# A change to a kernel

A Trainium2 kernel in Tile. Each change is traced through the code before it is run; then its result is given, and at the end why.

## The inputs

From the reference program:

~~~python
D_MODEL = 1024
BATCH = 1
SEQ = 512
DEPTH = 1
D_CONV = 1024
CONV_K = 31
D_RNN = 1280
LRU_HEADS = 16
LRU_BLOCK = D_RNN // LRU_HEADS
LRU_CONV_K = 4
LRU_C = 8.0
D_FF = ((int(math.ceil(8 * D_MODEL / 3)) + 255) // 256) * 256
IN_SPLITS = (2 * D_CONV, D_RNN, D_RNN, D_MODEL, D_MODEL)
D_IN = sum(IN_SPLITS)
EPS = 1e-6
D_FF_2 = 2816
N_MOD = 9
GLA_HEADS = 4
GLA_DK = D_MODEL // 2
GLA_DV = D_MODEL
GLA_HK = GLA_DK // GLA_HEADS
GLA_HV = GLA_DV // GLA_HEADS
GLA_RANK = 16
GLA_TAU = 16.0
GLA_CHUNK = 64
FOX_HEADS = 16
FOX_HD = D_MODEL // FOX_HEADS
FOX_W = FOX_HEADS * FOX_HD
Q_BLOCK = 128
SPLITS = (GLA_DK, GLA_DK, GLA_DV, GLA_RANK, GLA_DV, FOX_W, FOX_W, FOX_W, FOX_HEADS, D_MODEL, D_MODEL)
IN_COLS = 2 * GLA_DK + 2 * GLA_DV + GLA_RANK + 3 * FOX_W + FOX_HEADS + 2 * D_MODEL
_drawn_inputs = setup_inputs
def setup_inputs(seed=0):
    out = dict(first_inputs(seed))
    for name, value in second_inputs(seed + 1).items():
        if name != "x":
            out[name + "_2"] = value
    return out
def setup_inputs(seed=0):
    import zlib
    import numpy as np
    out = dict(_drawn_inputs(seed))
    spreads = {}
    factors = {'norm1_g': 4.742,
     'b_in': 2.683,
     'conv_dw_b': 10.443,
     'conv_ln_g': 28.54,
     'conv_ln_b': 29.64,
     'conv_b_out': 20.989,
     'lru_conv_b': 3.307,
     'lru_ba': 29.467,
     'lru_bx': 25.29,
     'norm2_g': 11.569,
     'norm_f_g': 2.668,
     'g_post_2': 3.064,
     'b_a_2': 4.912,
     'b_f_2': 52.408,
     'g_gla_2': 64.879,
     'w_pb_2': 4.3}
    for name, (base, spread) in spreads.items():
        noise = np.random.default_rng([zlib.crc32(name.encode()), seed]).standard_normal(out[name].shape)
        drawn = base * np.exp(spread * noise) if base else spread * noise
        out[name] = __import__('jax').numpy.asarray(drawn.astype(out[name].dtype))
    for name, factor in factors.items():
        out[name] = (out[name] * factor).astype(out[name].dtype)
    return out
~~~

## The kernel

This version passes the check below. Parts that the changes do not touch are left out, as marked.

~~~python
from collections import deque
from contextlib import ExitStack, nullcontext
import numpy as np
import concourse.bass as bass
import concourse.tile as tile
from concourse import mybir
from concourse.masks import make_identity
F32 = mybir.dt.float32
F32R = mybir.dt.float32r
BF16 = mybir.dt.bfloat16
U8 = mybir.dt.uint8
I32 = mybir.dt.int32
AF = mybir.ActivationFunctionType
ALU = mybir.AluOpType
AX = mybir.AxisListType
P = 128
T = 512
D = 1024
KT = D // P
NFF = 2816 // P
NRNN = 1280 // P
EPS = 1e-6
FULL = (0, T)
HALVES = ((0, T // 2), (T // 2, T))
_COLS = [
# ... lines 26 to 30 left out
COL = {}
# ... lines 32 to 35 left out
NCOL = _n
def lru_rows(m, k):
    return {m: (0, 0, 0), m - 1: (1, 0, 64), m + 1: (1, 64, 0)}[k]
def build(tc, I, O, dbg=None):
    nc = tc.nc
    ctx = ExitStack()
    PS = bass.MemoryType.PSUM
    cp = ctx.enter_context(tc.tile_pool(name="cp", bufs=1))
    wp = ctx.enter_context(tc.tile_pool(name="wp", bufs=1))
    sp = ctx.enter_context(tc.tile_pool(name="sp", bufs=1))
    ap = ctx.enter_context(tc.tile_pool(name="ap", bufs=1))
    pp = ctx.enter_context(tc.tile_pool(name="pp", bufs=1, space=PS))
    NA = 67
    NST, NHI, NLO = 5, 5, 5
    LA_D, LA_P = 4, 4
    NKEEP = {"w_mix_out": 3, "w_out": 3, "ffn_w2": 2}
    uid = [0]
    def nm(s):
        uid[0] += 1
        return f"{s}_{uid[0]}"
    def at(dt=F32, n="a"):
        return ap.tile([P, T], dt, tag="a", bufs=NA, name=nm(n))
    def small(w=4, n="s", dt=F32):
        return sp.tile([P, 8], dt, tag="s", bufs=24, name=nm(n))[:, :w]
    def pmm():
        return pp.tile([P, T], F32, tag="mm", bufs=3, name=nm("mm"))
    def pax():
        return pp.tile([P, T], F32, tag="ax", bufs=5, name=nm("ax"))
    act = nc.scalar.activation
    V = nc.vector
    G = nc.gpsimd
    mm = nc.tensor.matmul
    pcol = cp.tile([P, NCOL], F32, name="pcol")
    nc.scalar.dma_start(pcol, I["pcol"])
    def col(name, j=0, w=1):
        c = COL[name] + j
        return pcol[:, c:c + w]
    ident = cp.tile([P, P], F32, name="ident")
    make_identity(nc, ident)
    ones = cp.tile([P, P], F32, name="ones")
    G.memset(ones, 1.0)
    eps1 = cp.tile([P, 1], F32, name="eps1")
    G.memset(eps1, EPS)
    steps = []
    def add(units, fn, own=0.0, frac=1.0):
        us = sum(u[2] * u[3] / P * 0.647 * frac for u in units if u[0] == "w")
        steps.append((units, fn, us - own))
    def wunits(name, m, ktiles, cut):
        out, k = [], 0
        for c in cut:
            out.append(("w", I[name][m][:, k:k + c, :], c, P, (name, m, k)))
            k += c
        assert k == ktiles
        return out
    def split(src, hi, lo, eng=None):
        h = act(hi, src, AF.Copy)
        (eng or V).tensor_tensor(lo, src, hi, ALU.subtract)
        return h
    def mm3(out, whi, wlo, xh, xl, start, stop):
        mm(out, whi, xh, start=start, stop=False)
        mm(out, whi, xl, start=False, stop=False)
        mm(out, wlo, xh, start=False, stop=stop)
    def gemm(out, W, rhs, r=FULL, k0=0, K=None, M=P):
        K = len(rhs) if K is None else K
        k = k0
        for hi, lo, kc in W:
            for c in range(kc):
                h, l = rhs[k]
                mm3(out, hi[c][:, :M], lo[c][:, :M], h[:, r[0]:r[1]], l[:, r[0]:r[1]], k == 0, k == K - 1)
                k += 1
    bg = deque()
    credit = [0.0]
    NEXT = object()
    def later(us, fn):
        bg.append((us, fn))
    def runbg(us):
        credit[0] = min(credit[0] + us, 8.0)
        while bg and (bg[0] is NEXT or credit[0] >= 0.5 * bg[0][0]):
            it = bg.popleft()
            if it is NEXT:
                break
            credit[0] -= it[0]
            it[1]()
        if not bg:
            credit[0] = min(credit[0], 0.0)
    def flush(W=None):
        while bg:
            it = bg.popleft()
            if it is not NEXT:
                it[1]()
        credit[0] = 0.0
    deferred, now = [], [0]
    def defer(n, fn):
        deferred.append((now[0] + n, fn))
    def run_deferred(limit=None):
        due = [d for d in deferred if limit is None or d[0] <= limit]
        deferred[:] = [d for d in deferred if not (limit is None or d[0] <= limit)]
        for _, fn in due:
            fn()
    ones1 = ones[:, 0:1]
    def rstat(pc, accs, r):
        nt = (r[1] - r[0]) // P
        for i, acc in enumerate(accs):
            for j in range(nt):
                mm(pc[:, i * nt + j:i * nt + j + 1], acc[:, r[0] + P * j:r[0] + P * (j + 1)], ones1,
                   start=True, stop=True)
    def newton(y, t, a):
        V.tensor_tensor(t, y, y, ALU.mult)
        V.scalar_tensor_tensor(t, t, -0.5, a, ALU.mult, ALU.mult)
        V.scalar_tensor_tensor(y, t, 1.5, y, ALU.add, ALU.mult)
    def rsqrt(a, nt):
        y, t = small(nt), small(nt)
        V.tensor_scalar(t.bitcast(I32), a.bitcast(I32), 1, None, ALU.arith_shift_right)
        V.tensor_scalar(y.bitcast(I32), t.bitcast(I32), -1, 0x5F3759DF, ALU.mult, ALU.add)
        for _ in range(3):
            newton(y, t, a)
        return y
    def bcast(y, nt):
        return bcast2(diag(y, nt), nt)
    def diag(y, nt):
        dg = at(n="dg").rearrange("p (n t) -> p n t", t=P)[:, :nt]
        V.tensor_tensor(dg, ident.unsqueeze(1).to_broadcast([P, nt, P]),
                        y.unsqueeze(2).to_broadcast([P, nt, P]), ALU.mult)
        return dg
    def bcast2(dg, nt):
        R = pax()
        mm(R[:, :nt * P], ones, dg.rearrange("p n t -> p (n t)"), start=True, stop=True)
        return R[:, :nt * P]
    def rms_diag(acc, r, scale=1.0 / D, seed=False):
        nt = (r[1] - r[0]) // P
        pc = pax()
# ... lines 167 to 171 left out
        y, t = small(nt), small(nt)
        act(t, pc[:, :nt], AF.Sqrt, bias=eps1, scale=scale)
        V.reciprocal(y, t)
        newton(y, t, a)
        return diag(y, nt)
    def rms_rows(acc, r, scale=1.0 / D, seed=False):
        return bcast2(rms_diag(acc, r, scale, seed), (r[1] - r[0]) // P)
    def sumsq(acc, src, r, first, scale=1.0, eng=None):
        eng = eng or V
        if first:
            return act(acc[:, r[0]:r[1]], src, AF.Square, scale=scale)
        else:
            t = at(n="sq")
            s = act(t[:, r[0]:r[1]], src, AF.Square, scale=scale)
            eng.tensor_tensor(acc[:, r[0]:r[1]], acc[:, r[0]:r[1]], t[:, r[0]:r[1]], ALU.add)
            return s
    def pairs(n):
        return [(at(F32R, "hi"), at(F32R, "lo")) for _ in range(n)]
    def rs(t, r):
        return t[:, r[0]:r[1]]
    dcol = {}
    def derive(name, w, fn):
        t = cp.tile([P, w], F32, name="d_" + name)
        fn(t)
        dcol[name] = t
        return t
    def half(src, w):
        return lambda t: V.tensor_scalar(t, col(src, 0, w), 0.5, None, ALU.mult)
    def mk_brx(t):
        V.tensor_tensor(t, col("b_in", 16, 10), col("lru_conv_w", 0, 40).rearrange("p (j d) -> p j d", d=4)[:, :, 3],
                        ALU.mult)
        V.tensor_tensor(t, t, col("lru_conv_b", 0, 10), ALU.add)
    def mk_decay(t):
        lam = col("lru_lambda", 0, 10)
        e, w, w2, s = (cp.tile([P, 10], F32, name=nm("lam")) for _ in range(4))
        act(e, lam, AF.Abs)
        act(e, e, AF.Exp, scale=-1.0)
# ... lines 209 to 221 left out
    def derive_all():
        derive("hb_in", 52, half("b_in", 52))
        derive("hdw", 8 * 31, half("conv_dw_w", 8 * 31))
        derive("hba", 10, half("lru_ba", 10))
        derive("hbx", 10, half("lru_bx", 10))
        derive("brx", 10, mk_brx)
        derive("ndec", 10, mk_decay)
        derive("pdec", 10, lambda t: G.tensor_scalar(t, dcol["ndec"], -1.0, None, ALU.mult))
    mods = cp.tile([P, 72], F32, name="mods")
    crow = cp.tile([P, D], F32, name="crow")
    gp = cp.tile([P, 24], F32, name="gp")
    gq = cp.tile([P, 24], F32, name="gq")
    gfp = cp.tile([P, 8], F32, name="gfp")
    ada = {"n": 0}
    def ada_step():
        n = ada["n"]
        if n >= 72:
            return
        ada["n"] += 1
        def fn(W):
            w = W[0][:, 0]
            V.scalar_tensor_tensor(w, w, 1.0, crow, ALU.mult, ALU.mult, accum_out=mods[:, n:n + 1])
        add([("raw", I["w_ada"][n], 1, D)], fn, own=1.2)
    X = [at(n=f"x{m}") for m in range(KT)]
    H = {}
    def start(loads):
        loads(1)
        for m in range(KT):
            nc.sync.dma_start(X[m], I["x"][m])
            if m == 1:
                loads(2)
            if m == 5:
                loads(3)
    def start_tiles():
        H["xg"] = pairs(KT)
        acc = at(n="acc")
        last = H["w0"]
        for m in range(KT):
            h, l = H["xg"][m]
            g = col("norm1_g", m)
            with tc.issue_after(last):
                act(h, X[m], AF.Copy, scale=g)
            V.scalar_tensor_tensor(l, X[m], g, h, ALU.mult, ALU.subtract)
            last = sumsq(acc, X[m], FULL, m == 0).ins
            H["sq", m] = last
        derive_all()
        R = rms_rows(acc, FULL)
        H["R"] = at(n="R")
        H["R_last"] = act(H["R"], R, AF.Copy).ins
    def behind(hold):
        return tc.issue_after(H["h_last"]) if hold else nullcontext()
    late = []
    def norm_h(m0):
        def fn(W):
            if m0 == 0:
                nc.gpsimd.dma_start(crow, I["c_2"].partition_broadcast(P))
                H["h"] = pairs(KT)
            ts = []
            for m in (m0, m0 + 1):
                t = at(n="ht")
                V.scalar_tensor_tensor(t, X[m], col("norm1_g", m), H["R"], ALU.mult, ALU.mult)
                act(H["h"][m][0], t, AF.Copy)
                ts.append(t)
            for m in (m0, m0 + 1):
                h, l = H["h"][m]
                H["h_last"] = V.tensor_tensor(l, ts[m - m0], h, ALU.subtract).ins
            if m0 + 2 == KT:
                for f in late:
                    f()
                late[:] = [None]
        return fn
    def raw_z(W, t):
        ps = pmm()
        gemm(ps, W, H["xg"])
        V.tensor_tensor(t, ps, H["R"], ALU.mult)
        return t
    def delay(acc, u, d, w, b, first=False):
        if d == 0:
            act(acc, u, AF.Identity, bias=b, scale=w)
        elif first:
            V.memset(acc[:, 0:d], 0.0)
            act(acc[:, d:], u[:, :T - d], AF.Copy, scale=w)
        else:
            V.scalar_tensor_tensor(acc[:, d:], u[:, :T - d], w, acc[:, d:], ALU.mult, ALU.add)
    CV = [None] * KT
    EV = [None]
    def glu_step(m, raw=False):
        st = {}
        def fa(W):
            st["a"] = at(n="ga")
            if raw:
                pa = raw_z(W, st["a"])
            else:
                pa = pmm()
                gemm(pa, W, H["h"])
            EV[0] = act(st["a"], pa, AF.Identity, bias=col("b_in", m))
        def fg(W):
            u = at(n="th")
            if raw:
                pg = raw_z(W, u)
            else:
                pg = pmm()
                gemm(pg, W, H["h"])
            act(u, pg, AF.Tanh, bias=dcol["hb_in"][:, 8 + m:9 + m], scale=0.5)
            V.scalar_tensor_tensor(u, u, 1.0, st["a"], ALU.add, ALU.mult)
            cv = {}
            def taps(d0, d1):
                def f():
                    if d0 == 0:
                        cv["p"] = [pax(), pax()]
                    for d in range(d0, d1):
                        w = dcol["hdw"][:, m * 31 + 30 - d:m * 31 + 31 - d]
                        acc = cv["p"][d % 2]
                        delay(acc, u, d, w, col("conv_dw_b", m), first=d < 2)
                return f
            def total():
                CV[m] = at(n="cv")
                act(CV[m], cv["p"][0], AF.Copy)
                V.tensor_tensor(CV[m], CV[m], cv["p"][1], ALU.add)
            def convolve():
                taps(0, 2)()
                with behind(raw):
                    taps(2, 4)()
                for d in range(4, 31, 4):
                    later(0.72 * (min(31, d + 4) - d), taps(d, min(31, d + 4)))
                later(0.7, total)
                later(0.0, lambda: conv_sum(m))
            if raw:
                late.append(lambda: defer(2, convolve))
            else:
                defer(2, convolve)
        add(wunits("w_in", m, KT, [4, 4] if raw else [8]), fa, own=0.7 if raw else 0.0)
        add(wunits("w_in", 8 + m, KT, [8]), fg, own=1.4 if raw else 0.7)
    def conv_sum(m):
        if m == 1:
            H["cs"] = at(n="lnm")
            G.tensor_tensor(H["cs"], CV[0], CV[1], ALU.add)
        elif m > 1:
            G.tensor_tensor(H["cs"], H["cs"], CV[m], ALU.add)
    XB = [None] * NRNN
    XBP = [None] * NRNN
    XBN = [None] * NRNN
    def rx_step(j, raw=False):
        def fn(W):
            z, xb = at(n="rx"), at(n="xb")
            if raw:
                pz = raw_z(W, z)
                act(xb, pz, AF.Identity, bias=dcol["brx"][:, j:j + 1], scale=col("lru_conv_w", j * 4 + 3))
                EV[0] = act(z, pz, AF.Identity, bias=col("b_in", 16 + j))
                XB[j] = xb
                if late != [None]:
                    late.append(lambda: rest(z, xb, True))
                else:
                    rest(z, xb)
                return
            pz = pmm()
            gemm(pz, W, H["h"])
            act(z, pz, AF.Identity, bias=col("b_in", 16 + j))
            EV[0] = act(xb, pz, AF.Identity, bias=dcol["brx"][:, j:j + 1], scale=col("lru_conv_w", j * 4 + 3))
            XB[j] = xb
            rest(z, xb)
        def rest(z, xb, hold=False):
# ... lines 384 to 387 left out
            def parts():
                XBP[j] = (at(F32R, "xbh"), at(F32R, "xbl"))
                split(xb, *XBP[j])
            def sides(m):
                XBN[m] = (at(F32R, "xnh"), at(F32R, "xnl"))
# ... lines 393 to 402 left out
            for m in (j - 1, j) if j % 5 == 4 else (j - 1,) if j % 5 else ():
                defer(3, lambda m=m: sides(m))
        add(wunits("w_in", 16 + j, KT, [8]), fn, own=0.7 if raw else 2.9)
    GT = {}
    def gate_step(g, m):
        j = g * 5 + m
        def fn(W):
            (hi, lo, kc), = W
            for q, nmq in ((0, "hba"), (1, "hbx")):
                pg = pmm()
                mm3(pg, hi[2 * q], lo[2 * q], *XBP[j], True, False)
                mm3(pg, hi[2 * q + 1], lo[2 * q + 1], *XBN[j], False, True)
                th = at(n="gt")
                act(th, pg, AF.Tanh, bias=dcol[nmq][:, j:j + 1], scale=0.5)
                GT[q, j] = th
            r, ith = GT[0, j], GT[1, j]
            tt = at(n="tt")
            act(tt, r, AF.Tanh, bias=dcol["pdec"][:, j:j + 1], scale=dcol["pdec"][:, j:j + 1])
            act(r, r, AF.Exp, bias=dcol["ndec"][:, j:j + 1], scale=dcol["ndec"][:, j:j + 1])
            a2 = at(n="a2")
            GT[3, g] = act(a2, r, AF.Square)
            V.scalar_tensor_tensor(tt, a2, 1.0, tt, ALU.add, ALU.mult)
            V.scalar_tensor_tensor(XB[j], ith, 1.0, XB[j], ALU.add, ALU.mult)
            GT[2, j] = tt
        add([("w", I["lru_w"][j], 4, P)], fn, own=1.4)
    def scan_step(g):
        def fn(W):
            with tc.issue_after(EV[0].ins):
                for m in range(5):
                    j = g * 5 + m
                    act(GT[2, j], GT[2, j], AF.Sqrt, scale=0.25)
            for m in range(5):
                j = g * 5 + m
                V.tensor_tensor(XB[j], XB[j], GT[2, j], ALU.mult)
                V.tensor_tensor_scan(XB[j], GT[0, j], XB[j], 0.0, ALU.mult, ALU.add)
        add([], fn, own=9.4)
    HB = [None] * NRNN
    def rg_step(j):
        def fn(W):
            pz = pmm()
            gemm(pz, W, H["h"])
            ge = at(n="ge")
            EV[0] = act(ge, pz, AF.Gelu_apprx_tanh, bias=col("b_in", 26 + j))
            V.tensor_tensor(ge, ge, XB[j], ALU.mult)
            HB[j] = (at(F32R, "hbh"), at(F32R, "hbl"))
            split(ge, *HB[j])
        add(wunits("w_in", 26 + j, KT, [8]), fn, own=1.4)
    pool_steps = [0, 0]
    for it in ("g0 r0 r1 r2 r3 r4 g1 a0 r5 a1 g2 a2 r6 a3 g3 a4 r7 r8 s0 g4 r9 b0 g5 b1 g6 b2 g7 b3 b4 "
               "q0 q1 s1 q2 q3 q4 q5 q6 q7 q8 q9").split():
        n = int(it[1])
        if it in ("g0", "r0", "r1", "r2", "r3", "r4"):
            {"g": glu_step, "r": rx_step}[it[0]](n, raw=True)
            if it in ("r1", "r2", "r3"):
                for m in {"r1": (0, 2), "r2": (4,), "r3": (6,)}[it]:
                    add([], norm_h(m), own=2.9 + (12.0 if m == 6 else 0.0))
            if it == "r4":
                pool_steps[0] = len(steps)
            continue
        {"g": glu_step, "r": rx_step, "q": rg_step, "s": scan_step, "a": lambda m: gate_step(0, m),
         "b": lambda m: gate_step(1, m)}[it[0]](n)
    YB = [None] * KT
    def yb_step(m):
        st = {}
        def fz(W):
            pz = pmm()
            gemm(pz, W, H["h"])
            th = at(n="thb")
            act(th, pz, AF.Tanh, bias=dcol["hb_in"][:, 44 + m:45 + m], scale=0.5)
            st["th"] = th
        def fy(W):
            py = pmm()
            gemm(py, W, HB)
            V.scalar_tensor_tensor(st["th"], st["th"], 1.0, py, ALU.add, ALU.mult)
            YB[m] = st["th"]
        add(wunits("w_in", 44 + m, KT, [8]), fz)
        add(wunits("lru_w_out", m, NRNN, [5, 5]), fy, own=0.6)
        if m >= 8:
            ada_step()
    U2 = []
    def ln_mean():
        pc = pax()
        rstat(pc, [H["cs"]], FULL)
        y = small(4)
        V.tensor_scalar(y, pc[:, :4], 1.0 / D, None, ALU.mult)
        H["mean"] = bcast(y, 4)
        H["lnv"] = at(n="lnv")
    def ln_var(m):
        V.tensor_tensor(CV[m], CV[m], H["mean"], ALU.subtract)
        sumsq(H["lnv"], CV[m], FULL, m == 0)
    def ln_rstd():
        H["lnr"] = rms_rows(H["lnv"], FULL)
    def ln_out(m):
        V.tensor_tensor(CV[m], CV[m], H["lnr"], ALU.mult)
        s = act(CV[m], CV[m], AF.Silu, bias=col("conv_ln_b", m), scale=col("conv_ln_g", m))
        if m == 0:
            with tc.issue_after(s.ins):
                act(crow, crow, AF.Silu)
        U2.append((at(F32R, "u2h"), at(F32R, "u2l")))
        split(CV[m], *U2[m])
    def ln_push(W):
        later(0.9, ln_mean)
        for m in range(KT):
            later(1.4, lambda m=m: ln_var(m))
        later(3.0, ln_rstd)
        for m in range(KT):
            later(1.4, lambda m=m: ln_out(m))
    for m in range(KT):
        yb_step(m)
        if m == 0:
            add([], ln_push)
    M1, TA = [], [None] * KT
    def ga_step(m):
        def fn(W):
            pz = pmm()
            gemm(pz, W, H["h"])
            TA[m] = at(n="tha")
            act(TA[m], pz, AF.Tanh, bias=dcol["hb_in"][:, 36 + m:37 + m], scale=0.5)
        add(wunits("w_in", 36 + m, KT, [8]), fn)
    def ya_step(m):
        def fn(W):
            py = pmm()
            gemm(py, W, U2)
            y = at(n="ya")
            act(y, py, AF.Identity, bias=col("conv_b_out", m))
            V.scalar_tensor_tensor(y, TA[m], 1.0, y, ALU.add, ALU.mult)
            V.tensor_tensor(y, y, YB[m], ALU.add)
            hi, lo = at(F32R, "m1h"), at(F32R, "m1l")
            act(hi, y, AF.Copy, scale=0.5)
            V.scalar_tensor_tensor(lo, y, 0.5, hi, ALU.mult, ALU.subtract)
            M1.append((hi, lo))
        add(wunits("conv_w_out", m, KT, [8]), fn, own=1.8)
        ada_step()
    pool_steps[1] = len(steps)
    front = [len(steps)]
    for m in range(KT):
        ga_step(m)
    ln_steps = pool_steps[1] - 20, len(steps)
    add([], flush)
    for m in range(KT):
        ya_step(m)
    def frac(r):
        return (r[1] - r[0]) / T
    def product(name, src, cuts, done, ms, r, own, back=False, between=None):
        st = {}
        K = sum(cuts)
        todo = []
        k0 = 0
        for c in cuts:
            todo += [(m, k0, c) for m in ms]
            k0 += c
        if back:
            todo.reverse()
        count = {m: 0 for m in ms}
        for m, k0, c in todo:
            count[m] += 1
            n = count[m]
            def fn(W, m=m, k0=k0, c=c, n=n):
                if n == 1:
                    st[m] = pmm()
                (hi, lo, _), = W
                for k in range(c):
                    h, l = src[k0 + k]
                    mm3(rs(st[m], r), hi[k], lo[k], rs(h, r), rs(l, r), n == 1 and k == 0,
                        n == len(cuts) and k == c - 1)
                if n == len(cuts):
                    done(rs(st[m], r), m, r)
            add([("w", I[name][m][:, k0:k0 + c, :], c, P, (name, m, k0))], fn, frac=frac(r),
                own=own if n == len(cuts) else 0.0)
            if between:
                between()
    edges = []
    def boundary(name, src, cuts, done, nfull, epi, first_half=None, between=None):
        for m in range(nfull):
            product(name, src, cuts, done, [m], FULL, 0.6, between=between)
        last = list(range(nfull, KT))
        product(name, src, cuts, done, last, HALVES[0], 0.34)
        e0 = len(steps)
        add([], lambda W: bg.extend(epi(HALVES[0])))
        product(name, src, cuts, done, last, HALVES[1], 0.34, back=True)
        add([], flush)
        add([], lambda W: bg.extend(epi(HALVES[1])))
        if first_half:
            first_half(HALVES[0])
        add([], flush)
        edges.append((e0, len(steps)))
    def acc_sumsq(key, src, m, r, scale=1.0):
        if key not in H:
            H[key] = at(n="acc")
            H[key, "seen"] = set()
        seen = H[key, "seen"]
        first = all(t not in seen for t in range(r[0], r[1], T // 2))
        seen.update(range(r[0], r[1], T // 2))
        sumsq(H[key], src, r, first, scale=scale)
    def mix_done(ps, m, r):
        V.tensor_tensor(rs(X[m], r), rs(X[m], r), ps, ALU.add)
        acc_sumsq("acc", rs(X[m], r), m, r)
    def normed(r, R, pre):
        def grp(m0):
            def f():
                ts = []
                for m in range(m0, m0 + 4):
                    t = at(n="ht")
                    pre(m, rs(t, r), R[0])
                    ts.append(t)
                for m in range(m0, m0 + 4):
                    post_split(m, rs(ts[m - m0], r), r)
            return f
        return [(3.3, grp(0)), (3.3, grp(4))]
    SH = [None]
    def post_split(m, t, r):
        h, l = H["h"][m]
        h, l = rs(h, r), rs(l, r)
        if SH[0] is None:
            split(t, h, l)
        else:
            sh = SH[0](m)
            act(h, t, AF.Identity, bias=sh)
            V.scalar_tensor_tensor(l, t, sh, h, ALU.add, ALU.subtract)
    def n2_half(r):
        R = [None]
        def f0():
            if r[0] == 0:
                H["h"] = M1
            R[0] = rms_rows(H["acc"], r)
        def pre(m, t, R):
            V.scalar_tensor_tensor(t, rs(X[m], r), col("norm2_g", m), R, ALU.mult, ALU.mult)
        def end():
            if r[1] == T:
                del H["acc"]
                SH[0] = lambda m: mods[:, m:m + 1]
        return [(1.3, f0)] + normed(r, R, pre) + [(0.0, end)]
    CUT22 = [8, 7, 7]
    NH = 6
    NF = 4
    def ffn_pair(u, PF, j, r, back=False, between=None):
        st = {}
        def fin():
            s = rs(st["s"], r)
            V.tensor_tensor(s, s, rs(st["u"], r), ALU.mult)
            if j >= len(PF):
                PF.append((at(F32R, "pfh"), at(F32R, "pfl")))
            h, l = PF[j]
            split(s, rs(h, r), rs(l, r))
        def fg(W):
            pg = pmm()
            gemm(rs(pg, r), W, H["h"], r)
            st["s"] = at(n="fs")
            act(rs(st["s"], r), rs(pg, r), AF.Silu)
            if back:
                fin()
        def fu(W):
            st["u"] = pmm()
            gemm(rs(st["u"], r), W, H["h"], r)
            if not back:
                fin()
        ug, uu = u(j)
        two = [(ug, fg), (uu, fu)]
        for i, (w, f) in enumerate(two[::-1] if back else two):
            add([w], f, frac=frac(r), own=1.2 * frac(r) if i else 0.0)
            if between:
                between()
    def ffn_first(u, PF):
        def f(r):
            for j in range(NH):
                ffn_pair(u, PF, j, r) if r[0] == 0 else ffn_pair(u, PF, NH - 1 - j, r, True)
        return f
    def ffn_rest(u, PF, between=None):
        ffn_first(u, PF)(HALVES[1])
        for j in range(NH, NFF):
            ffn_pair(u, PF, j, FULL, between=between)
    PF1, PF2, PF3 = [], [], []
    u1 = lambda j: wunits("ffn_w1", j, KT, [8]) + wunits("ffn_w3", j, KT, [8])
    u2 = lambda j: wunits("w_gu1", j, KT, [8]) + wunits("w_gu1", NFF + j, KT, [8])
    u3 = lambda j: wunits("w_gu2", j, KT, [8]) + wunits("w_gu2", NFF + j, KT, [8])
    boundary("w_mix_out", M1, [8], mix_done, 0, n2_half, ffn_first(u1, PF1))
    def ada_between():
        H["ada"] = H.get("ada", 0.0) + 1.75
        while H["ada"] >= 1.0:
            H["ada"] -= 1.0
            ada_step()
    ffn_rest(u1, PF1, ada_between)
    def mods_done(W):
        V.tensor_tensor(mods, mods, col("b_ada_2", 0, 72), ALU.add)
        for i in range(3):
            c = slice(8 * i, 8 * i + 8)
            V.scalar_tensor_tensor(gp[:, c], mods[:, 24 * i + 8:24 * i + 16], 1.0, col("g_pre_2", 8 * i, 8),
                                   ALU.add, ALU.mult)
            V.scalar_tensor_tensor(gq[:, c], mods[:, 24 * i + 16:24 * i + 24], 0.5 if i != 1 else 1.0,
                                   col("g_post_2", 8 * i, 8), ALU.mult, ALU.mult)
        V.tensor_tensor(gfp, gp[:, 0:8], col("norm_f_g", 0, 8), ALU.mult)
    def ffn1_done(ps, m, r):
        V.tensor_tensor(rs(X[m], r), rs(X[m], r), ps, ALU.add)
        acc_sumsq("acc", rs(X[m], r), m, r)
        acc_sumsq("acc2", rs(X[m], r), m, r, scale=col("norm_f_g", m))
    def nf_half(r):
        R, R1 = [None], [None]
        def f0():
            if r[0] == 0:
                H["h"] = PF1[:KT]
            nt = (r[1] - r[0]) // P
            pc = pax()
            rstat(pc, [H["acc"], H["acc2"]], r)
            a, b = small(nt), small(nt)
            V.tensor_scalar(a, pc[:, :nt], 1.0 / D, EPS, ALU.mult, ALU.add)
            r1 = rsqrt(a, nt)
            V.scalar_tensor_tensor(b, pc[:, nt:2 * nt], 1.0 / D, r1, ALU.mult, ALU.mult)
            V.tensor_tensor(b, b, r1, ALU.mult)
            V.tensor_scalar(b, b, EPS, None, ALU.add)
            r2 = rsqrt(b, nt)
            V.tensor_tensor(r2, r2, r1, ALU.mult)
            R[0] = bcast(r2, nt)
            R1[0] = bcast(r1, nt)
        def pre(m, t, R):
            V.scalar_tensor_tensor(t, rs(X[m], r), gfp[:, m:m + 1], R, ALU.mult, ALU.mult)
        def xs():
            for m in range(KT):
                V.scalar_tensor_tensor(rs(X[m], r), rs(X[m], r), col("norm_f_g", m), R1[0], ALU.mult, ALU.mult)
            if r[1] == T:
                del H["acc"], H["acc2"]
        return [(2.5, f0)] + normed(r, R, pre) + [(3.2, xs)]
    def ada_rest():
        ada_step()
        if ada["n"] == 72 and "end" not in ada:
            ada["end"] = True
            add([], mods_done)
    boundary("ffn_w2", PF1, CUT22, ffn1_done, NF, nf_half, ffn_first(u2, PF2), ada_rest)
    assert "end" in ada
    def y_done(i, ps, m, r):
        if "Y" not in H:
            H["Y"] = [None] * KT
        if H["Y"][m] is None:
            H["Y"][m] = at(n="y")
        act(rs(H["Y"][m], r), ps, AF.Copy, scale=gq[:, 8 * i + m:8 * i + m + 1])
        acc_sumsq("accy", ps, m, r)
    def post_half(i, src, last=False):
        def epi(r):
            Y = H["Y"]
            Ry, R = [None], [None]
            nt = (r[1] - r[0]) // P
            def f0():
                Ry[0] = rms_diag(H["accy"], r, seed=last and r[1] == T)
            def upd(m0):
                def f():
                    for m in range(m0, m0 + 2):
                        y, x = rs(Y[m], r), rs(X[m], r)
                        V.tensor_tensor(y, y, Ry[0], ALU.mult)
                        V.tensor_tensor(x, x, y, ALU.add)
                        if last:
                            nc.sync.dma_start(O["out"][m][:, r[0]:r[1]], x)
                        else:
                            acc_sumsq("accx", x, m, r)
                return f
            def f2():
                if r[0] == 0:
                    H["h"] = src[:KT]
                    SH[0] = lambda m: mods[:, 24 * (i + 1) + m:24 * (i + 1) + m + 1]
                R[0] = rms_diag(H["accx"], r)
            def f1():
                Ry[0] = bcast2(Ry[0], nt)
            def f3():
                R[0] = bcast2(R[0], nt)
            def pre(m, t, R):
                V.scalar_tensor_tensor(t, rs(X[m], r), gp[:, 8 * (i + 1) + m:8 * (i + 1) + m + 1], R,
                                       ALU.mult, ALU.mult)
            def end():
                if r[1] == T:
                    del H["accy"], H["Y"]
                    H.pop("accx", None)
# ... lines 772 to 777 left out
    HK, HV, HD = 128, 256, 64
    reset = cp.tile([P, T], U8, name="reset")
# ... lines 780 to 782 left out
    LEVELS = [64, 32, 16, 8, 4, 2, 1]
    lmask = cp.tile([P, 7, P], U8, name="lmask")
    maskb = cp.tile([P, P], BF16, name="maskb")
    identb = cp.tile([P, P], BF16, name="identb")
# ... lines 787 to 807 left out
    Q, K_, LA, S = [None] * 4, [None] * 4, [None] * 4, {}
    VA, VB, OA, OAP, RW = [[], []], [[], []], [], [], {}
    QH, KH, PR, PTT, OB = {}, {}, {}, {}, [None] * KT
    def small_half(r):
        def fn(W):
            ps = pmm()
            gemm(ps[0:48, r[0]:r[1]], W, H["h"], r, M=48)
            if "al" not in S:
                S["al"], S["fz"] = at(n="al"), at(n="fz")
            act(S["al"][0:16, r[0]:r[1]], ps[0:16, r[0]:r[1]], AF.Copy)
            act(S["fz"][32:48, r[0]:r[1]], ps[32:48, r[0]:r[1]], AF.Identity, bias=col("b_f_2")[32:48])
        add([("w", I["w2sm"], 8, 48, "w2sm")], fn, frac=frac(r) * 2.6)
    def fox_row(h):
        for i, F in enumerate(S["F"]):
            G.dma_start(KH[h][0][HD + i:HD + i + 1], F[32 + h:33 + h])
    def fox_qk(h2, isq, r=FULL, row=True):
        def fn(W):
            ps = pmm()
            gemm(rs(ps, r), W, H["h"], r)
            for e in range(2):
                h = 2 * h2 + e
                L = QH if isq else KH
                if h not in L:
                    L[h] = (at(F32R, "qa" if isq else "ka"), at(F32R, "qb" if isq else "kb"))
                    if isq:
                        G.memset(L[h][0][HD:HD + 2].bitcast(F32), 1.0)
                a, b = (rs(t, r) for t in L[h])
                hi, lo = a[0:HD], b[HD:] if isq else b[0:HD]
                copy = b[0:HD] if isq else b[HD:]
                pe = ps[e * HD:(e + 1) * HD, r[0]:r[1]]
                if isq:
                    act(hi, pe, AF.Copy, scale=HD ** -0.5)
                    V.scalar_tensor_tensor(lo, pe, HD ** -0.5, hi, ALU.mult, ALU.subtract)
                else:
                    split(pe, hi, lo)
                act(copy, hi, AF.Copy)
                if not isq and row:
                    fox_row(h)
        add(wunits("w2fm", (16 if isq else 24) + h2, KT, [8]), fn, frac=frac(r), own=1.2 * frac(r))
    NPRE, NQA = 1, 3
    def mix_first(r):
        todo = [lambda: small_half(r)]
        for j in range(NQA):
            for isq in (True, False):
                todo.append(lambda j=j, isq=isq: qa_step(j, isq, r))
        for j in range(NPRE):
            for isq in (True, False):
                todo.append(lambda j=j, isq=isq: fox_qk(j, isq, r, False))
        for f in todo if r[0] == 0 else todo[::-1]:
            f()
    def qa_step(j, isq, r=FULL):
        def fn(W):
            ps = pmm()
            gemm(rs(ps, r), W, H["h"], r)
            L = Q if isq else K_
            if L[j] is None:
                L[j] = at(n="qk")
            act(rs(L[j], r), rs(ps, r), AF.Copy, scale=HK ** -0.5 if isq else 1.0)
        add(wunits("w2fm", j if isq else 4 + j, KT, [8]), fn, frac=frac(r))
    boundary("w_dn1", PF2, CUT22, lambda *a: y_done(0, *a), NF, post_half(0, PF2), mix_first)
    mix_first(HALVES[1])
    xd = ctx.enter_context(tc.tile_pool(name="xd", bufs=1, space=bass.MemoryType.DRAM)).tile([KT, P, T], F32, name="xd")
    def x_out(W):
        for m in range(KT):
            nc.sync.dma_start(xd[m], X[m])
            X[m] = None
    def x_in(W):
        for m in range(KT):
            X[m] = at(n="x")
            nc.sync.dma_start(X[m], xd[m])
    add([], x_out)
    def logsig(zs, sl):
        es = [at(n="ls") for _ in zs]
        for z, e in zip(zs, es):
            act(e[sl], z[sl], AF.Abs)
        for e in es:
            act(e[sl], e[sl], AF.Exp, scale=-1.0)
        for e in es:
            act(e[sl], e[sl], AF.Ln, bias=1.0)
        for z, e in zip(zs, es):
            V.scalar_tensor_tensor(z[sl], z[sl], 0.0, e[sl], ALU.min, ALU.subtract)
    def forget(W):
        fz = S.pop("fz")
        q = slice(32, 48)
        logsig([fz], q)
        F = at(n="F")
        V.tensor_tensor_scan(F[q], ones[q, 0:1].to_broadcast([16, T]), fz[q], 0.0, ALU.mult, ALU.add)
        V.tensor_scalar(F[q], F[q], -1.0, None, ALU.mult)
        S["F"] = at(F32R, "Fh"), at(F32R, "Fl")
        split(F[q], S["F"][0][q], S["F"][1][q])
        for h in range(2 * NPRE):
            fox_row(h)
    def decays(W):
        al, w = S.pop("al2"), S.pop("w_a2")
        for j in range(4):
            ps = pax()
            mm(ps, w[0:80, j * P:(j + 1) * P], al[0:80], start=True, stop=True)
            z = at(n="la")
            act(z, ps, AF.Identity, bias=col("b_a_2", j))
            LA[j] = z
        logsig(LA, slice(0, P))
        for j in range(4):
            V.tensor_tensor_scan(LA[j], reset, LA[j], 0.0, ALU.mult, ALU.add)
# ... lines 911 to 925 left out
    VST = {}
    def v_steps(g, dst, k0=0, k1=4, heads=False):
        st = VST.setdefault(g, {})
        for kp in range(k0, k1):
            def fn(W, kp=kp):
                if kp == 0:
                    st["ps"] = [pax() for _ in range(4)]
                (hi, lo, kc), = W
                for c in range(2):
                    k = 2 * kp + c
                    h, l = H["h"][k]
                    for t in range(4):
                        sl = slice(t * P, (t + 1) * P)
                        o = st["ps"][t]
                        mm(o, h[:, sl], hi[c], start=k == 0, stop=False)
                        mm(o, l[:, sl], hi[c], start=False, stop=False)
                        mm(o, h[:, sl], lo[c], start=False, stop=k == 7)
                if kp == 3:
                    for t in range(4):
                        dst.append((at(F32R, "vh"), at(F32R, "vl")))
                        if heads:
                            for i, v in enumerate(dst[t]):
                                v = v.rearrange("p (h q c) -> p h q c", q=2, c=HD)
                                z = st["ps"][t][:, i * T // 2:(i + 1) * T // 2].rearrange("p (h c) -> p h c", c=HD)
                                split(z, v[:, :, 0], v[:, :, 1])
                        else:
                            split(st["ps"][t], *dst[t])
            add([("w", I["w2v"][g, kp], 2, T)], fn, own=2.4 if kp == 3 else 0.0)
    def r_step(j):
        def fn(W):
            ps = pmm()
            gemm(ps, W, H["h"])
            w = at(n="rw")
            act(w, ps, AF.Tanh, scale=0.5)
            V.scalar_tensor_tensor(w, w, 1.0, ps, ALU.add, ALU.mult)
            RW[j] = w
        add(wunits("w2fm", 8 + j, KT, [8]), fn, own=0.6)
    ITAU = 1.0 / 16.0
    def gla_level(h, l):
        def f():
            m = LEVELS[l]
            b, q, k = LA[h], Q[h], K_[h]
            n = T // (2 * m)
            v = lambda t: t.rearrange("p (n c) -> p n c", c=2 * m)
            if l == 0:
                S["A", h] = at(n="A")
                G.memset(S["A", h], 0.0)
            E = at(n="E")
            bv, ev = v(b), v(E)
            ref = bv[:, :, m - 1:m].to_broadcast([P, n, m])
            V.tensor_tensor(ev[:, :, :m], ref, bv[:, :, :m], ALU.subtract)
            V.tensor_tensor(ev[:, :, m:], bv[:, :, m:], ref, ALU.subtract)
            act(E, E, AF.Exp, scale=ITAU)
            V.tensor_tensor(ev[:, :, :m], ev[:, :, :m], v(k)[:, :, :m], ALU.mult)
            V.tensor_tensor(ev[:, :, m:], ev[:, :, m:], v(q)[:, :, m:], ALU.mult)
            S["E", h, l] = E
        return f
    def gla_join(h, l):
        def f():
            m = LEVELS[l]
            E = S.pop(("E", h, l))
            ps = pax()
            for j in range(4):
                sl = slice(j * P, (j + 1) * P)
                mm(ps[:, sl], E[:, sl], E[:, sl], start=True, stop=True)
            A3, p3 = (t.rearrange("p (n t) -> p n t", t=P) for t in (S["A", h], ps))
            if m == 64:
                V.tensor_copy(A3[0:64, :, 64:], p3[0:64, :, 64:])
            else:
                V.copy_predicated(A3, lmask[:, l - 1].unsqueeze(1).to_broadcast([P, 4, P]), p3)
        return f
    def gla_diag(h):
        def f():
            ps = pax()
            for j in range(4):
                sl = slice(j * P, (j + 1) * P)
                mm(ps[:, sl], K_[h][:, sl], Q[h][:, sl], start=True, stop=True)
            A3, p3 = (t.rearrange("p (n t) -> p n t", t=P) for t in (S["A", h], ps))
            V.copy_predicated(A3, lmask[:, 6].unsqueeze(1).to_broadcast([P, 4, P]), p3)
        return f
    def gla_off(h):
        def f():
            b, q, k = LA[h], Q[h], K_[h]
            blk = lambda t, j, n=1: t[:, j * P:(j + n) * P]
            tot = small(4)
            V.tensor_scalar(tot, b.rearrange("p (n t) -> p n t", t=P)[:, :, P - 1], ITAU, None, ALU.mult)
            et = small(4)
            act(et, tot, AF.Exp)
            eq, ek = at(n="eq"), at(n="ek")
            act(blk(eq, 1, 2), blk(b, 1, 2), AF.Exp, scale=ITAU)
            act(blk(eq, 0), blk(b, 3), AF.Exp, scale=ITAU)
            V.tensor_tensor(blk(eq, 1, 2), blk(eq, 1, 2), blk(q, 1, 2), ALU.mult)
            V.tensor_tensor(blk(eq, 0), blk(eq, 0), blk(q, 3), ALU.mult)
            V.tensor_scalar(blk(eq, 3), blk(eq, 0), et[:, 2:3], None, ALU.mult)
            for j in range(3):
                act(blk(ek, j), blk(b, j), AF.Exp, scale=-ITAU, bias=tot[:, j:j + 1])
            V.tensor_tensor(blk(ek, 0, 3), blk(ek, 0, 3), blk(k, 0, 3), ALU.mult)
            V.tensor_scalar(blk(ek, 3), blk(ek, 0), et[:, 1:2], None, ALU.mult)
            p0, p1 = pax(), pax()
            mm(p0[:, 0:P], blk(ek, 0), blk(eq, 1), start=True, stop=True)
            mm(p0[:, P:3 * P], blk(ek, 3), blk(eq, 2, 2), start=True, stop=True)
            mm(p1[:, 0:2 * P], blk(ek, 1), blk(eq, 2, 2), start=True, stop=True)
            mm(p1[:, 2 * P:3 * P], blk(ek, 2), blk(eq, 0), start=True, stop=True)
            A = S.pop(("A", h))
            hl = [(at(F32R, "Ah"), at(F32R, "Al")) for _ in range(3)]
            dst = [(0, 0), (1, 0), (2, 0), (2, 2)]
            for j, (i, o) in enumerate(dst):
                split(blk(A, j), blk(hl[i][0], o), blk(hl[i][1], o))
            for i, o, n, src in ((0, 1, 3, p0[:, 0:3 * P]), (1, 1, 2, p1[:, 0:2 * P]), (2, 1, 1, p1[:, 2 * P:3 * P])):
                split(src, blk(hl[i][0], o, n), blk(hl[i][1], o, n))
            S["AT", h] = [tuple(blk(hl[i][q], o, 4 - j) for q in (0, 1)) for j, (i, o) in enumerate(dst)]
        return f
    def gla_out(h):
        def f():
            AT = S.pop(("AT", h))
            acc = at(n="acc")
            os = []
            for i in range(2):
                ps = pax()
                c = slice((h % 2) * HV + i * P, (h % 2) * HV + (i + 1) * P)
                for j in range(4):
                    vh, vl = VA[h // 2][j]
                    mm3(ps[:, j * P:], vh[:, c], vl[:, c], *AT[j], j == 0, j == 3)
                o = at(n="oa")
                act(o, ps, AF.Copy)
                sumsq(acc, ps, FULL, i == 0)
                os.append(o)
            S["o", h] = os, rms_diag(acc, FULL, 1.0 / HV)
        return f
    def gla_norm(h):
        def f():
            os, dg = S.pop(("o", h))
            R = bcast2(dg, 4)
            for i, o in enumerate(os):
                j = 2 * h + i
                V.scalar_tensor_tensor(o, o, col("g_gla_2", j), R, ALU.mult, ALU.mult)
                V.scalar_tensor_tensor(o, o, 0.5, RW.pop(j), ALU.mult, ALU.mult)
                OA.append(o)
        return f
    def oa_split(W):
        while OA:
            OAP.append((at(F32R, "oah"), at(F32R, "oal")))
            split(OA.pop(0), *OAP[-1])
    def push(fs):
        add([], lambda W: bg.extend(fs))
    def gla(h):
        out = []
        for l in range(8):
            if l < 7:
                out.append((1.6, gla_level(h, l)))
            if l > 0:
                out += [NEXT, (0.5, gla_join(h, l - 1))] if l == 7 else [(0.5, gla_join(h, l - 1))]
        return out + [(0.6, gla_diag(h)), (3.2, gla_off(h)), NEXT, (1.4, gla_out(h)), NEXT, (2.6, gla_norm(h))]
# ... lines 1079 to 1112 left out
        ps = pax()
# ... lines 1114 to 1128 left out
    def slot(n):
        def fn(W):
            if n < 16:
                fox_scores(n)
            if 0 <= n - 2 < 16:
                fox_out(n - 2)
            if 0 <= n - 1 < 16:
                fox_trans(n - 1)
        add([], fn, own=5.0 if n < 16 else 2.0)
    TG, T2, MG = [None] * KT, [None] * KT, []
    def gate(wj, m):
        def fn(W):
            ps = pmm()
            gemm(ps, W, H["h"])
            TG[m] = at(n="mg")
            act(TG[m], ps, AF.Tanh, scale=0.5)
        add(wunits("w2fm", wj, KT, [8]), fn)
    def val_b(m):
        def fn(W):
            ps = pmm()
            gemm(ps, W, OB)
            V.scalar_tensor_tensor(TG[m], TG[m], 1.0, ps, ALU.add, ALU.mult)
            T2[m] = TG[m]
        add(wunits("w_pb", m, KT, [8]), fn, own=0.6)
    def val_a(m):
        def fn(W):
            ps = pmm()
            gemm(ps, W, OAP)
            y = TG[m]
            V.scalar_tensor_tensor(y, y, 1.0, ps, ALU.add, ALU.mult)
            V.tensor_tensor(y, y, T2[m], ALU.add)
            hi, lo = at(F32R, "mh"), at(F32R, "ml")
            act(hi, y, AF.Copy, scale=0.5)
            V.scalar_tensor_tensor(lo, y, 0.5, hi, ALU.mult, ALU.subtract)
            MG.append((hi, lo))
        add(wunits("w_pa", m, KT, [8]), fn, own=1.8)
    def side_b(m):
        gate(40 + m, m)
        val_b(m)
# ... lines 1168 to 1231 left out
    def dma_to(n):
        while pos["d"] < min(n, len(flat)):
            kind, src, kc, w = flat[pos["d"]][0][:4]
            st = wp.tile([P, 8 * P], F32, tag="st", bufs=NST, name=nm("st"))
            st = st[:, :kc * w].rearrange("p (k c) -> p k c", c=w)
            nc.sync.dma_start(st, src)
            staged[pos["d"]] = st
            pos["d"] += 1
    def prep_one(step):
        n = pos["p"]
        if 1 <= n <= 5:
            with tc.issue_after(H["sq", 1] if n == 1 else H["sq", KT - 1] if n < 4 else H["R_last"]):
                prep_next(step)
        else:
            prep_next(step)
    def prep_next(step):
# ... lines 1248 to 1250 left out
        st = staged.pop(n)
        if kind == "raw":
            ready[n] = st
        else:
# ... lines 1255 to 1262 left out
            else:
                hi = wp.tile([P, 8 * P], F32R, tag="whi", bufs=NHI, name=nm("whi"))
                lo = wp.tile([P, 8 * P], F32R, tag="wlo", bufs=NLO, name=nm("wlo"))
# ... lines 1266 to 1274 left out
    def live(step):
        return sum(1 for n, v in ready.items() if isinstance(v, tuple) and n not in kept and last[n] >= step)
# ... lines 1277 to 1309 left out
def pack(inputs):
    f = {k: np.asarray(v) for k, v in inputs.items()}
    A = {}
    def cols(v):
        v = np.asarray(v).reshape(-1, P)
        return v.T
# ... lines 1316 to 1331 left out
    def blocks(w):
        k, m = w.shape
        return np.ascontiguousarray(w.reshape(k // P, P, m // P, P).transpose(2, 1, 0, 3))
# ... lines 1335 to 1365 left out
def kernel(**inputs):
# ... lines 1367 to 1370 left out
    I = {n: nc.dram_tensor(n, a.shape, mybir.dt.from_np(a.dtype), kind="ExternalInput").ap()
         for n, a in arrays.items()}
    out = nc.dram_tensor("out", (KT, P, T), F32, kind="ExternalOutput").ap()
# ... lines 1374 to 1379 left out
~~~

## The check

Each version is built for the chip and then run in the instruction-level simulator with its race detector on. The run must end, and the outputs must be finite and agree with the reference within bounds. A version can fail by a data race, a semaphore race, a deadlock, NaN or inf, wrong values, a read of memory that it has not written, or a refusal by the build. The simulator fills memory that was never written with NaN and refuses most reads of bytes that still belong to an earlier tile. Tile gives a tile its slot at its first write; tiles of one tag take their slots in the order in which the code first writes them, while other ready work may be reordered; a deadlock over slots is found when the kernel is built.

## Change 1, to the kernel above

~~~diff
--- before.py
+++ after.py
@@ -477,7 +477,7 @@
             YB[m] = st["th"]
         add(wunits("w_in", 44 + m, KT, [8]), fz)
         add(wunits("lru_w_out", m, NRNN, [5, 5]), fy, own=0.6)
-        if m >= 8:
+        if m % 2:
             ada_step()
     U2 = []
     def ln_mean():
@@ -519,6 +519,7 @@
             TA[m] = at(n="tha")
             act(TA[m], pz, AF.Tanh, bias=dcol["hb_in"][:, 36 + m:37 + m], scale=0.5)
         add(wunits("w_in", 36 + m, KT, [8]), fn)
+        ada_step()
     def ya_step(m):
         def fn(W):
             py = pmm()
@@ -594,9 +595,56 @@
         first = all(t not in seen for t in range(r[0], r[1], T // 2))
         seen.update(range(r[0], r[1], T // 2))
         sumsq(H[key], src, r, first, scale=scale)
-    def mix_done(ps, m, r):
-        V.tensor_tensor(rs(X[m], r), rs(X[m], r), ps, ALU.add)
-        acc_sumsq("acc", rs(X[m], r), m, r)
+    def mix_g(m):
+        h, l = H["xg"][m]
+        act(h, X[m], AF.Copy, scale=col("norm2_g", m))
+        V.scalar_tensor_tensor(l, X[m], col("norm2_g", m), h, ALU.mult, ALU.subtract)
+    def mix_steps():
+        H["xg"] = pairs(KT)
+        def done(ps, m, r):
+            V.tensor_tensor(X[m], X[m], ps, ALU.add)
+            mix_g(m)
+            acc_sumsq("acc", X[m], m, FULL)
+        for m in range(KT):
+            product("w_mix_out", M1, [8], done, [m], FULL, 2.9)
+            ada_step()
+    def n2_rows(W):
+        R = rms_rows(H["acc"], FULL)
+        H["R"] = at(n="R")
+        act(H["R"], R, AF.Copy)
+        del H["acc"]
+    def n2_tiles(m0):
+        def f():
+            if m0 == 0:
+                H["h"] = M1
+            for m in range(m0, m0 + 2):
+                t = at(n="ht")
+                V.scalar_tensor_tensor(t, X[m], col("norm2_g", m), H["R"], ALU.mult, ALU.mult)
+                post_split(m, t, FULL)
+        return f
+    def n2_end(W):
+        flush()
+        SH[0] = lambda m: mods[:, m:m + 1]
+    def ffn_raw(u, PF, j):
+        st = {}
+        ug, uu = u(j)
+        def fg(W):
+            pg = pmm()
+            gemm(pg, W, H["xg"])
+            s = st["s"] = at(n="fs")
+            V.tensor_tensor(s, pg, H["R"], ALU.mult)
+            act(s, s, AF.Silu)
+        def fu(W):
+            pu = pmm()
+            gemm(pu, W, H["xg"])
+            t = at(n="fu")
+            V.tensor_tensor(t, pu, H["R"], ALU.mult)
+            V.tensor_tensor(t, t, st["s"], ALU.mult)
+            PF.append((at(F32R, "pfh"), at(F32R, "pfl")))
+            split(t, *PF[j])
+        add([ug], fg, own=0.7)
+        add([uu], fu, own=2.1)
+        ada_step()
     def normed(r, R, pre):
         def grp(m0):
             def f():
@@ -619,19 +667,6 @@
             sh = SH[0](m)
             act(h, t, AF.Identity, bias=sh)
             V.scalar_tensor_tensor(l, t, sh, h, ALU.add, ALU.subtract)
-    def n2_half(r):
-        R = [None]
-        def f0():
-            if r[0] == 0:
-                H["h"] = M1
-            R[0] = rms_rows(H["acc"], r)
-        def pre(m, t, R):
-            V.scalar_tensor_tensor(t, rs(X[m], r), col("norm2_g", m), R, ALU.mult, ALU.mult)
-        def end():
-            if r[1] == T:
-                del H["acc"]
-                SH[0] = lambda m: mods[:, m:m + 1]
-        return [(1.3, f0)] + normed(r, R, pre) + [(0.0, end)]
     CUT22 = [8, 7, 7]
     NH = 6
     NF = 4
@@ -675,13 +710,21 @@
     u1 = lambda j: wunits("ffn_w1", j, KT, [8]) + wunits("ffn_w3", j, KT, [8])
     u2 = lambda j: wunits("w_gu1", j, KT, [8]) + wunits("w_gu1", NFF + j, KT, [8])
     u3 = lambda j: wunits("w_gu2", j, KT, [8]) + wunits("w_gu2", NFF + j, KT, [8])
-    boundary("w_mix_out", M1, [8], mix_done, 0, n2_half, ffn_first(u1, PF1))
+    NR = 3
+    mix_steps()
+    add([], n2_rows)
+    for j in range(NR):
+        ffn_raw(u1, PF1, j)
+        if j == 0:
+            add([], lambda W: bg.extend((2.9, n2_tiles(m)) for m in range(0, KT, 2)))
+    add([], n2_end)
     def ada_between():
-        H["ada"] = H.get("ada", 0.0) + 1.75
+        H["ada"] = H.get("ada", 0.0) + 0.85
         while H["ada"] >= 1.0:
             H["ada"] -= 1.0
             ada_step()
-    ffn_rest(u1, PF1, ada_between)
+    for j in range(NR, NFF):
+        ffn_pair(u1, PF1, j, FULL, between=ada_between)
     def mods_done(W):
         V.tensor_tensor(mods, mods, col("b_ada_2", 0, 72), ALU.add)
         for i in range(3):
~~~

### Trace

1. Hunks in order.
 - `yb_step`: `if m >= 8` (never true for m 0..7) becomes `if m % 2`, adding an `ada_step` after yb 1, 3, 5, 7. Touches `w_ada` staging (tag `st`), `crow`, `mods[:, n]`.
 - `ga_step`: one `ada_step` each, 8 in all.
 - `mix_done` is replaced by `mix_g`, `mix_steps`, `n2_rows`, `n2_tiles`, `n2_end` and `ffn_raw`. These use tag `a` (16 tiles for `xg`, one `R`), `mm` and `ax` banks, and `M1` as the later `h`.
 - `n2_half` is removed.
 - The `boundary("w_mix_out", ...)` call is replaced by full-width steps, with three raw FFN pairs. `ada_between` goes from 1.75 to 0.85, and the pair loop runs `range(3, 22)`.

2. Does the ada count still reach 72 before `assert "end" in ada`? Steps from yb 4, ga 8, ya 8, mix 8 and raw 3 give 31. The 19 remaining pairs call `ada_between` twice each: 38 * 0.85 = 32.3, so 32 steps, total 63. `boundary("ffn_w2", ..., NF=4)` calls `ada_rest` 4 * 3 = 12 times. The ninth brings 72 and adds `mods_done`. The assert holds, and `mods_done` still precedes the `nf_half` items that read `gfp`.

3. What does each ada step read? `V.scalar_tensor_tensor(w, w, 1.0, crow, ALU.mult, ALU.mult, accum_out=mods[:, n:n + 1])` takes `crow` as it stands in program order. Two printed lines write `crow`: the DMA `nc.gpsimd.dma_start(crow, I["c_2"].partition_broadcast(P))` in `norm_h(0)`, and `act(crow, crow, AF.Silu)` inside `ln_out(0)`. In the passing version the first ada step belongs to `ya_step(0)`, after `add([], flush)`, so `ln_out(0)` has always been traced by then.

4. When is `ln_out(0)` traced now? `ln_push` is added after yb 0 and appends `ln_mean` (0.9), eight `ln_var` (1.4 each), `ln_rstd` (3.0), then `ln_out(0)` (1.4). The items ahead of `ln_out(0)` cost 0.9 + 11.2 + 3.0 = 15.1. `bg` is first in, first out, and `runbg` takes an item only with credit at least half its cost, so about 15.8 must be earned. The steps between `ln_push` and the first ada step are yb 1's `fz`, 8 * 0.647 = 5.18, and `fy`, 10 * 0.647 - 0.6 = 5.87: 11.05 together.

5. Could stored credit make up the gap? While no `NEXT` is in the queue, as here, `runbg` ends with an empty queue and `credit[0] = min(credit[0], 0.0)`, or with a head item costing more than twice the credit. The dearest convolution item costs 0.72 * 4 = 2.88, so carried credit is below 1.44, and conv items left in the queue only add to the cost. At most 1.44 + 11.05 = 12.5 is available against 15.8. The driver that calls `runbg` is among the left-out lines. On the printed credit rule, with each step's own us given as credit, ada step 0 is traced before `ln_out(0)`. The ada step's own value of -1.2 supplies no credit.

6. Can Tile repair the order? It tracks dependencies from the traced order. The ada step is a VectorE read of `crow`, and the later Silu is a ScalarE write of it, which Tile orders as write after read. The Silu must then wait for the read. No race arises and the bytes are written, by the DMA. The product is w·c instead of w·silu(c), which is finite and wrong.

7. How far does the error spread? `mods[:, 0]` is wrong for certain. Ada step 1, after yb 3, comes after 22.1 more credit (less 1.2), so it may see Silu if the conv backlog was nil. With the convolution of `g7` (27 taps deferred, about 19.4, plus earlier backlog) still queued, it would not. `mods[:, m]` is the shift that `SH[0] = lambda m: mods[:, m:m + 1]` adds to tile m of `h` for the `w_gu1` product. `mods_done` adds only the bias and does not recompute it. With c of order one, c and silu(c) differ by more than half on many entries. One tile of 128 features, or several, enters that feed-forward with a shift off by a sizable fraction. The result is scaled by `gq` and added into `X`. The size of `w_ada` is not shown, but an error of this kind far exceeds the rounding that the three-product split preserves.

8. Mix steps: `product(..., FULL, 2.9)` calls `done` once per m. `X[m]` is updated, then `mix_g` forms `hi = X*g` and `lo = X*g - hi`, the same form as `start_tiles`. `acc_sumsq` with FULL has `first` true at m = 0 (offsets 0 and 256 unseen) and false afterwards. `xg` is written before `ffn_raw` reads it. Closed.

9. Is overwriting `M1` safe? `n2_tiles` writes `M1` after all eight products have been traced, and Tile orders the write behind those matmul reads. `ffn_raw` reads `H["xg"]` and `H["R"]`, not `H["h"]`. `n2_end` flushes before pair 3 reads `H["h"]`, and sets `SH[0]` only after the flush, so the n2 split carries no shift. Row scaling by `H["R"]` after the product equals scaling before it. Closed.

10. Slots of tag `a`, 67: in the raw steps X 8 + M1 16 + xg 16 + R 1 + PF 6 = 47 plus a few temporaries. At the last pair X 8 + h 16 + PF 42 + `fs` 1 = 67. The final `pfh` is written after the last gemm on `h`, whose tiles are then released. `xg` and `R` are out of use long before. The total fits.

11. Operands: `V.tensor_tensor(s, pg, H["R"], ALU.mult)` has one PSUM and one SBUF input, within the Trainium skill's PSUM rule of at most one tensor input from PSUM for VectorE. `pg` and `pu` rotate in the three `mm` banks, each evacuated in its own step. `ln_steps` and `edges` feed left-out lines and cannot be judged.

12. Weighing: the reworked mix and FFN path closes everywhere it was tested. The early ada steps read `crow` before its Silu, and Tile enforces exactly that order. The forecast is a run that ends with finite outputs that disagree with the reference. The remaining doubt is the scale of `w_ada` against the bounds, and the unseen driver.

Verdict before the run: it gives wrong values (chance of passing: 12 in 100).

### Result

The version deadlocked.

~~~text
DeadlockException: Deadlock detected!
Tile ax_267_1160 (needed by I-1162, InstMemset from kernel.py::302) is waiting for a slot of tag 'ax' of pool 'pp' (bufs=5); all of that tag's slots are held by ax_187_767, ax_188_768, ax_225_957, ax_226_958, ax_266_1159.
Tile xb_275_1209 (needed by I-1236, InstActivation from kernel.py::380) is waiting for a slot of tag 'a' of pool 'ap' (bufs=67); all of that tag's slots are held by cv_253_1119, gt_179_743, gt_196_819, gt_217_933, gt_234_1013, gt_258_1135, hi_101_435, hi_103_437, hi_105_439, hi_107_441, hi_109_443, hi_111_445, hi_113_447, hi_115_449, hi_30_140, hi_32_142, hi_34_144, hi_36_146, hi_38_148, hi_40_150, hi_42_152, hi_44_154, lo_102_436, lo_104_438, lo_106_440, lo_108_442, lo_110_444, lo_112_446, lo_114_448, lo_116_450, lo_31_141, lo_33_143, lo_35_145, lo_37_147, lo_39_149, lo_41_151, lo_43_153, lo_ [cut]
Tile mm_300_1350 (needed by I-1351, InstMatmult from kernel.py::95) is waiting for a slot of tag 'mm' of pool 'pp' (bufs=3); all of that tag's slots are held by mm_276_1210, mm_283_1266, mm_292_1309.
Tile whi_301_1384 (needed by I-1386, InstActivation from kernel.py::91) is waiting for a slot of tag 'whi' of pool 'wp' (bufs=5); all of that tag's slots are held by whi_263_1153, whi_271_1202, whi_277_1255, whi_284_1292, whi_293_1336.
Tile st_314_1426 (needed by I-1427, InstDMACopy from kernel.py::1280) is waiting for a slot of tag 'st' of pool 'wp' (bufs=5); all of that tag's slots are held by st_273_1206, st_279_1259, st_286_1296, st_295_1340, st_303_1388.
If the tiles on a line above must be live at the same time, raise bufs= for their tag or give some of them another tag.
  line 1417, in kernel: with tile.TileContext(nc) as tc:
~~~

## Trying a fix

The tag `a` line lists `hi_30` to `hi_44` and `lo_31` to `lo_43` before it is cut. The change's `mix_steps` runs `H["xg"] = pairs(KT)` while steps are listed: X takes names 1 to 8, these pairs 9 to 24. `start_tiles` then rebinds the key; five names, 25 to 29, likely come between, so its pairs are 30 to 45. `mix_g` looks the key up at run time and writes those early pairs again. Their release waits for `ffn_raw`, so 16 of 67 slots stay taken while `xb_275` waits; the `ax`, `mm`, `whi` and `st` lines follow likely from that. The pairs must be made when the mix product runs; `done` at m 0 is the first user. Step 6's early read of `crow` is mended too, with Silu traced inside ada step 0.

~~~diff
--- before.py
+++ after.py
@@ -241,4 +241,6 @@
         def fn(W):
             w = W[0][:, 0]
+            if n == 0:
+                act(crow, crow, AF.Silu)
             V.scalar_tensor_tensor(w, w, 1.0, crow, ALU.mult, ALU.mult, accum_out=mods[:, n:n + 1])
         add([("raw", I["w_ada"][n], 1, D)], fn, own=1.2)
@@ -496,7 +498,4 @@
         V.tensor_tensor(CV[m], CV[m], H["lnr"], ALU.mult)
         s = act(CV[m], CV[m], AF.Silu, bias=col("conv_ln_b", m), scale=col("conv_ln_g", m))
-        if m == 0:
-            with tc.issue_after(s.ins):
-                act(crow, crow, AF.Silu)
         U2.append((at(F32R, "u2h"), at(F32R, "u2l")))
         split(CV[m], *U2[m])
@@ -601,6 +600,7 @@
         V.scalar_tensor_tensor(l, X[m], col("norm2_g", m), h, ALU.mult, ALU.subtract)
     def mix_steps():
-        H["xg"] = pairs(KT)
         def done(ps, m, r):
+            if m == 0:
+                H["xg"] = pairs(KT)
             V.tensor_tensor(X[m], X[m], ps, ALU.add)
             mix_g(m)
~~~

The early pairs now end with the raw input products and free 16 slots of tag `a`; the fresh pairs appear after the last `ya_step`, when 47 tiles plus temporaries fit in 67. `crow` passes through Silu once, before its first reader and after the DMA traced in `norm_h(0)`. The remaining risk is the left-out driver: `ln_steps` and `edges` now cover other steps, and more `w_ada` tiles share the five `st` slots. Chance of passing: 80 in 100.

The patched version passed the check.

The run confirms that the patched version builds and gives values within bounds; it was not run on a chip. The patch cures the fault and keeps the change, but gives up the ordering of the `crow` Silu behind that of `ln_out(0)`. No run tested the `crow` hunks alone. A step before the first mix product could also make the pairs. The forecast's "more `w_ada` tiles" is false: 72 share `st` in both versions, some only earlier. The names 25 to 29 were a guess at left-out lines.

## Why change 1 failed

A tile keeps its slot until all its accessors are done. A name in a shared dictionary therefore decides how long a tile lives, since a closure uses whatever the key names when it runs. The earlier kernel never used `H["xg"]` after the raw input steps, which protected those slots.

On a chip. The build stops while the instructions are being ordered, so no program exists and nothing reaches a chip.

The trace in hindsight. Step 8's sentence "`xg` is written before `ffn_raw` reads it" is true of either set, since `mix_g` writes whichever tiles the key names. Its "Closed" was not earned: it never asked when the assignment executes. Step 10 sums only the FFN phase, not the convolution phase where the pinned tiles matter, so its total does not show that the slots suffice throughout. Step 12 is false where it says that the reworked path closes and forecasts a run that ends; the build stopped. Three printed places would have shown it: the assignment stands in the body of `mix_steps`, outside `done`; `mix_steps()` is called bare among the `add` calls; and `start_tiles` assigns the same key and reads `H["w0"]`, which no printed line sets, a sign that it runs later, with the driver.

Recounts hold for 63 + 9 = 72 ada steps, 15.8 against 12.5 credit, and 8 + 16 + 42 + 1 = 67.

The second fault, ada steps reading `crow` before its Silu, follows from the printed credit rule, but no run showed it, since the build stopped first. Step 7's "wrong for certain" is therefore too strong: step 5 had noted that the driver is among the left-out lines. The patched version lacks it: the Silu now sits in ada step 0, ahead of its own read.

To carry over. In a kernel that builds a list of closures and runs it later, check for each shared-dictionary key whether the assignment runs at listing or at execution, and which assignment is latest when each closure reads it. When a change reuses such a key late in the program, recount the slots for the whole stretch in which the old tiles would stay live.
